# A change to a kernel

A Trainium2 kernel in Tile. Each change is traced through the code before it is run; then its result is given, and at the end why.

## The inputs

From the reference program:

~~~python
D_MODEL = 1024
BATCH = 1
SEQ = 2048
DEPTH = 1
DEC_BATCH = 1
DEC_SEQ = 32
PAST_LEN = 128
CHUNK = 64
WINDOW = 128
WINDOW_CHUNKS = WINDOW // CHUNK
N_HEADS = 8
N_KV_HEADS = 2
HEAD_DIM = 64
GROUP = N_HEADS // N_KV_HEADS
ATTN_DIM = N_HEADS * HEAD_DIM
KV_DIM = N_KV_HEADS * HEAD_DIM
CONV_DIM = 512
CONV_WIDTH = 3
PLE_DIM = 256
ROPE_THETA = 10000.0
EPS = 1e-6
NEG = -1e30
SPLIT_SIZES = (ATTN_DIM, KV_DIM, KV_DIM, ATTN_DIM, CONV_DIM, CONV_DIM, CONV_DIM, CONV_DIM, D_MODEL, D_MODEL)
IN_DIM = 2 * ATTN_DIM + 2 * KV_DIM + 4 * CONV_DIM + 2 * D_MODEL
kernel_name = "hybrid_swa_sink_shortconv_stream_step"
_drawn_inputs = setup_inputs
def setup_inputs(seed: int = 0) -> dict:
    key = jax.random.key(seed)
    ks = jax.random.split(key, 20)
    f32 = jnp.float32
    L = min(WINDOW, PAST_LEN)
    nrm = lambda k_, shape, s: jax.random.normal(k_, shape, f32) * s
    return {
        "x_prompt": nrm(ks[0], (BATCH, SEQ, D_MODEL), 1.0),
        "x_sample": nrm(ks[1], (DEC_BATCH, DEC_SEQ, D_MODEL), 1.0),
        "p_prompt": nrm(ks[2], (DEPTH, BATCH, SEQ, PLE_DIM), 1.0),
        "p_sample": nrm(ks[3], (DEPTH, DEC_BATCH, DEC_SEQ, PLE_DIM), 1.0),
        "cache_k": nrm(ks[4], (DEPTH, DEC_BATCH, L, N_KV_HEADS, HEAD_DIM), 1.0),
        "cache_v": nrm(ks[5], (DEPTH, DEC_BATCH, L, N_KV_HEADS, HEAD_DIM), 1.0),
        "state_conv": nrm(ks[6], (DEPTH, DEC_BATCH, CONV_WIDTH - 1, CONV_DIM), 1.0),
        "ln_g": 1.0 + nrm(ks[7], (DEPTH, D_MODEL), 0.05),
        "w_in": nrm(ks[8], (DEPTH, D_MODEL, IN_DIM), D_MODEL ** -0.5),
        "q_norm_g": 1.0 + nrm(ks[9], (DEPTH, HEAD_DIM), 0.05),
        "k_norm_g": 1.0 + nrm(ks[10], (DEPTH, HEAD_DIM), 0.05),
        "sink": nrm(ks[11], (DEPTH, N_HEADS), 0.5),
        "conv_w": nrm(ks[12], (DEPTH, CONV_WIDTH, CONV_DIM), CONV_WIDTH ** -0.5),
        "w_attn_out": nrm(ks[13], (DEPTH, ATTN_DIM, D_MODEL), ATTN_DIM ** -0.5),
        "w_conv_out": nrm(ks[14], (DEPTH, CONV_DIM, D_MODEL), CONV_DIM ** -0.5),
        "w_o": nrm(ks[15], (DEPTH, D_MODEL, D_MODEL), D_MODEL ** -0.5),
        "w_ple_gate": nrm(ks[16], (DEPTH, D_MODEL, D_MODEL), D_MODEL ** -0.5),
        "w_ple_proj": nrm(ks[17], (DEPTH, PLE_DIM, D_MODEL), PLE_DIM ** -0.5),
    }
def setup_inputs(seed=0):
    import zlib
    import numpy as np
    out = dict(_drawn_inputs(seed))
    spreads = {}
    factors = {'q_norm_g': 8.0, 'sink': 64.0}
    for name, (base, spread) in spreads.items():
        noise = np.random.default_rng([zlib.crc32(name.encode()), seed]).standard_normal(out[name].shape)
        drawn = base * np.exp(spread * noise) if base else spread * noise
        out[name] = __import__('jax').numpy.asarray(drawn.astype(out[name].dtype))
    for name, factor in factors.items():
        out[name] = (out[name] * factor).astype(out[name].dtype)
    return out
~~~

## The kernel

This version passes the check below. Parts that the changes do not touch are left out, as marked.

~~~python
from contextlib import ExitStack
import concourse.bass as bass
import concourse.tile as tile
from concourse import mybir
from concourse._compat import with_exitstack
F32 = mybir.dt.float32
F32R = mybir.dt.float32r
AF = mybir.ActivationFunctionType
ALU = mybir.AluOpType
AX = mybir.AxisListType
P = 128
D = 1024
TP = 2048
TS = 32
TT = TP + TS
KT = 8
HALVES = [(0, 512), (1024, 528)]
QM = 528
BLOCKS = [(0, 512), (512, 512), (1024, 528), (1552, 528)]
# ... lines 20 to 26 stand in the diff
AHEAD = 2
KP = 41
FIRST = 6
SECOND = 4
EPS = 1e-6
SCALE = 0.125
UQ, UGA, UC, UM, UY, UO, UPG, UPP = 0, 6, 10, 26, 42, 50, 58, 66
@with_exitstack
def tile_hybrid_stream_step(ctx: ExitStack, tc: tile.TileContext, x, xT, pT, wu, consts, rope, ckT, cv_dup,
                            ck_raw, cv_raw, yT, kpo, vpo, cpo, kso, vso, cso):
    nc = tc.nc
    add, sub, mul = ALU.add, ALU.subtract, ALU.mult
    const = ctx.enter_context(tc.tile_pool(name="const", bufs=1))
    wp = ctx.enter_context(tc.tile_pool(name="wp", bufs=WB))
    tp = ctx.enter_context(tc.tile_pool(name="tp", bufs=14))
    dram = ctx.enter_context(tc.tile_pool(name="dram", bufs=1, space=bass.MemoryType.DRAM))
    psp = ctx.enter_context(tc.tile_pool(name="psp", bufs=8, space=bass.MemoryType.PSUM))
# ... lines 44 to 46 left out
        return psp.tile([P, 512], F32, tag="ps", name=name)
    def tmp(name, dt=F32, cols=W):
        return tp.tile([P, cols], dt, tag="t", name=name)
    def scratch(name, cols=TT):
        return dram.tile([P, cols], F32, tag=name, name=name)
# ... lines 52 to 66 left out
    now, fin, seq, events = [0.0], [0.0], [0], []
    busy = {"V": 0.0, "S": 0.0, "G": 0.0, "Y": 0.0}
    live = {"ps": 0, "P": 0, "ph": 0, "qs": 0, "q": 0, "r": 0, "z": 0, "ga": 0, "tmp": 0, "wf": 0, "k": 0, "kx": 0, "v": 0}
    limit = {"ps": 8, "P": 2, "ph": 1, "qs": 1, "q": 1, "r": 1, "z": 1, "ga": 2, "tmp": 14, "wf": 8, "k": KP, "kx": 20, "v": NV // 2 - 1}
# ... lines 71 to 78 left out
    def cost(key, op, kw):
        if op == "dma_start":
            return 0.9 if kw.get("accum_op") is not None else 0.57 if key == "G" else 0.42
        n = size(kw["out"])
        if key == "T":
            return max(0.109, 0.00044 * n + 0.0064)
        if key == "S":
            return 0.2 + 0.00082 * n + (0.13 if kw.get("accum_out") is not None else 0.0)
        if key == "G":
            return 2.03 if kw.get("op") == ALU.pow else 0.35 + 0.0021 * n
# ... lines 89 to 91 left out
    class Engine:
        def __init__(self, key, engine):
            self.key, self.engine = key, engine
        def __getattr__(self, op):
            f = getattr(self.engine, op)
            def call(**kw):
                us = cost(self.key, op, kw)
                if self.key == "T":
                    now[0] += us
                    end = now[0]
                else:
                    busy[self.key] = end = max(busy[self.key], now[0]) + us
                if op == "dma_start":
                    if wire[0] is None:
                        end += 6.6 if kw.get("accum_op") is not None else 5.2
# ... lines 107 to 109 left out
                fin[0] = max(fin[0], end)
                return f(**kw)
            return call
    eV, eS, eG, eT, eY = [Engine(*x) for x in (("V", nc.vector), ("S", nc.scalar), ("G", nc.gpsimd), ("T", nc.tensor),
                                           ("Y", nc.sync))]
    def at(us, fn, need=None, rank=0):
        events.append((us, rank, seq[0], fn, need or {}))
# ... lines 117 to 120 left out
    def fits(need):
        return all(busy[n] <= now[0] + 0.35 if t == "@" else live[t] + n + (max(banks[0], floor[0]) if t == "ps" else 0) <= limit[t]
# ... lines 123 to 127 left out
    def go(g, us=None, need=None, rank=0):
        def step():
            fin[0] = now[0]
            try:
                need = next(g)
            except StopIteration:
                return
            if need is None:
                at(fin[0] - 0.1, step, None, rank)
            else:
                at(fin[0] + SEM, step, need, rank)
        at(now[0] if us is None else us, step, need, rank)
    def due():
        while True:
            for e in sorted((e for e in events if e[0] <= now[0]), key=order[0]):
                if fits(e[4]):
                    break
# ... lines 145 to 150 left out
    def idle(us=0.1):
        now[0] += us
        due()
    def restart():
        assert not events
        now[0], banks[0], wire[0] = 0.0, 0, None
        for x in (busy, live):
# ... lines 158 to 160 left out
    z_q = dram.tile([P, 6, TT], F32, tag="z_q", name="z_q")
    z_ga = dram.tile([P, 4, TT], F32, tag="z_ga", name="z_ga")
    z_at = dram.tile([P, 4, TT], F32, tag="z_at", name="z_at")
# ... lines 164 to 167 left out
    def split(hi, lo, src):
        nc.scalar.copy(out=hi, in_=src)
        nc.vector.tensor_tensor(out=lo, in0=src, in1=hi.bitcast(F32), op=sub)
    def split_half(hi, lo, src):
        nc.scalar.activation(out=hi, in_=src, func=AF.Copy, scale=0.5)
        nc.vector.scalar_tensor_tensor(out=lo, in0=src, scalar=0.5, in1=hi.bitcast(F32), op0=mul, op1=sub)
# ... lines 174 to 178 left out
    G = len(groups)
# ... lines 180 to 182 left out
    steps.append([(0, 0, 6)])
# ... lines 184 to 212 left out
    for i in range(G):
        steps += [[(0, i, 7)], [(0, i, 5)]]
        steps += [[(0, i + 1, 6)]] if i + 1 < G else [[seconds.pop(0)] for _ in range(2)]
        steps += [[(0, i, 3)], [(0, i, 4)]]
        while begun <= i + AHEAD and begun < G:
            steps += [[(0, begun, p)] for p in ((1,) if begun < FIRST + SECOND else (1, 2))]
            begun += 1
# ... lines 220 to 240 stand in the diff
    for s in steps:
        for s_ in s:
            key = ("s", *s_) if len(s_) == 3 else ("l", *s_[1:3], tile_of(s_[1], s_[3]))
            if key not in worder:
# ... lines 245 to 251 stand in the diff
    WS = {7: 0, 5: 1, 6: 2, 3: 3}
    raw_of, made, used = {}, [], [0]
    raws = [0]
    ahead, raws_ahead = [4], [2]
    def quad(name):
        return wp.tile([P, 4, P], F32, tag="wf", name=name, bufs=8)
    def load_quad(u, s, name):
        t = quad(name)
        nc.sync.dma_start(out=t, in_=wu[u, :, 4 * s:4 * s + 4, :])
        return t
    sums = {}
    def make_sums(g):
        _, _, u1, u2 = groups[g]
        a11, a21, a22, a12 = [load_quad(u, s, f"a{g}_{i}") for i, (u, s) in
                              enumerate(((u1, 0), (u2, 0), (u2, 1), (u1, 1)))]
        sc = quad(f"sc{g}")
        nc.vector.tensor_tensor(out=sc, in0=a11, in1=a21, op=add)
        nc.vector.tensor_tensor(out=a21, in0=a21, in1=a22, op=add)
        nc.vector.tensor_tensor(out=a11, in0=a11, in1=a21, op=add)
        nc.vector.tensor_tensor(out=a12, in0=a12, in1=a11, op=add)
# ... lines 272 to 288 stand in the diff
        if key[0] == "pp":
            return UPP + key[2] // 2, key[2] % 2
        if key[0] == "B" and key[4] not in WS:
            u = key[2] + key[3]
            return {1: (u, 0), 2: (u, 1), 4: (u + 4, 1)}[key[4]]
        return None
    def load_w(i):
        key = worder[i]
        if key[0] == "q":
            return load_quad(key[2], key[3], f"wr{i}")
        if key[0] == "pp":
# ... lines 300 to 302 left out
        _, h, g, p = key
        _, _, u1, u2 = groups[g]
        if p in (1, 2):
            return load_quad(u1, p - 1, f"wr{i}")
        if h == 0:
            if g not in sums:
                make_sums(g)
            return sums[g].pop(p)
# ... lines 311 to 313 left out
        nc.sync.dma_start(out=t, in_=wsum[g][:, WS[p]])
        return t
    quads_of = {}
    def load_second(g, p, name):
# ... lines 318 to 320 left out
        nc.sync.dma_start(out=t, in_=wsum[g][:, WS[3]])
        return t
    def load_set(gs, p, t, i):
# ... lines 324 to 326 left out
        elif len(gs) == 1:
            d[1] = quad(f"wr{i}")
            nc.gpsimd.tensor_tensor(out=d[1][:, 0:2], in0=d[0][:, 0::2], in1=d[0][:, 1::2], op=add)
        elif t == 1:
# ... lines 331 to 333 left out
            for o, v, w in ((d[1][:, 0:2], a[:, 0::2], b[:, 0::2]), (b[:, 0::2], b[:, 0::2], b[:, 1::2]),
                            (d[1][:, 2:4], a[:, 0::2], b[:, 0::2]), (d[3], a[:, 1::2], d[1][:, 2:4])):
                (nc.vector if p == 2 else nc.gpsimd).tensor_tensor(out=o, in0=v, in1=w, op=add)
            del d[0]
        return d[t] if t == 0 else d.pop(t)
    gone = [0]
    def prefetch(upto):
        upto = min(upto, len(worder))
        while len(made) < upto:
            i = len(made)
            while raws[0] < min(i + raws_ahead[0], len(worder)):
                raw_of[raws[0]] = load_w(raws[0])
                raws[0] += 1
            w = wp.tile([P, 2, 4, P], F32R, tag="w", name=f"w{i}")
            n = 2 if worder[i][0] == "l" and worder[i][3] == (3 if len(worder[i][1]) == 2 else 1) else 4
            split(w[:, 0, :n], w[:, 1, :n], raw_of.pop(i)[:, :n])
            made.append(w)
    def next_w(key):
        i = used[0]
        assert worder[i] == key, (worder[i], key)
        used[0] += 1
        prefetch(gone[0] + ahead[0])
        return made[i]
# ... lines 357 to 360 left out
    def row(name, dt=F32):
        return kp.tile([P, QM], dt, tag="k", name=name)
    def xrow(name, dt=F32):
        return xp.tile([P, QM], dt, tag="x", name=name)
    def pair(name, of=row):
        return of(f"{name}_h", F32R), of(f"{name}_l", F32R)
    def x_split(h, p, k, q, src):
        X[p, k] = pair(f"x{h}_{p}_{k}", xrow if p in (3, 4) or (p == 5 and (k >= 2 or h)) else row)
        split(X[p, k][0][:, :q], X[p, k][1][:, :q], src[:, :q])
    def rms_rows(name, q, mean):
        tiles = [(o, min(P, q - o)) for o in range(0, q, P)]
# ... lines 372 to 381 left out
        for i, (o, n) in enumerate(tiles):
            nc.tensor.transpose(out=rps[o // 512][:, o % 512:o % 512 + n], in_=dg[:n, i], identity=ident[:n, :n])
        nc.scalar.copy(out=rb[:, :min(q, 512)], in_=rps[0][:, :min(q, 512)])
        if q > 512:
            nc.scalar.copy(out=rb[:, 512:q], in_=rps[1][:, :q - 512])
        return rb
    def mean_of_tokens(name, t0):
        def mean(tiles, rs):
# ... lines 390 to 392 left out
            for i, (o, n) in enumerate(tiles):
# ... lines 394 to 397 left out
            nc.vector.scalar_tensor_tensor(out=rs[:, :m], in0=ms[:, 0, :m], scalar=EPS, in1=ms[:, 1, :m],
                                           op0=add, op1=add)
# ... lines 400 to 408 left out
    B, T = {}, {}
# ... lines 410 to 498 left out
    def consume(h, g, r, j, t, pss):
        kind, n, _, _ = groups[g]
# ... lines 501 to 597 left out
        ps = s.pop(b) if q in "BDC" else s[b]
# ... lines 599 to 629 left out
        elif groups[gs[0]][0] in ("Cu", "Bg"):
# ... lines 631 to 637 left out
    def run(todo):
# ... lines 639 to 645 left out
        for key in todo:
# ... lines 647 to 653 left out
        for (h, g, _), pss in zip(todo, banks):
# ... lines 655 to 657 left out
            def copy(name):
                t = tmp(f"{name}{h}_{g}")
                for ps, (c0, cn) in zip(pss, subs):
                    nc.scalar.copy(out=t[:, c0:c0 + cn], in_=ps[:, :cn])
                return t
# ... lines 663 to 715 left out
    def hilo0(h, lo, src, key, after=None):
        yield {"@": "S"}
        eS.copy(out=h, in_=src)
# ... lines 719 to 726 left out
        eY.dma_start(out=t[:, :512], in_=pT[k * P:(k + 1) * P, 512 * b:512 * b + 512])
# ... lines 728 to 732 left out
        eY.dma_start(out=raw, in_=wu[UPP + h // 2, :, 4 * (h % 2):4 * (h % 2) + 4, :])
# ... lines 734 to 737 left out
        eY.dma_start(out=cst, in_=consts)
# ... lines 739 to 742 left out
        eY.dma_start(out=v[:, :q0], in_=xT[k * P:(k + 1) * P, j * q0:(j + 1) * q0])
# ... lines 744 to 761 left out
        tiles = [(o, P) for o in range(0, q0, P)]
# ... lines 763 to 782 left out
        eS.copy(out=rb[:, :q0], in_=rps[:, :q0])
# ... lines 784 to 811 left out
        T[k] = xrow(f"T1_{k}")
# ... lines 813 to 831 left out
    def sums0():
# ... lines 833 to 837 left out
        sc = quad("sc0")
# ... lines 839 to 850 left out
        _, h, g, p = worder[i]
        t = quad(f"wr{i}")
        eY.dma_start(out=t, in_=wu[groups[g][2], :, 4 * (p - 1):4 * p, :])
# ... lines 854 to 864 left out
        eS.copy(out=w[:, 0], in_=src)
# ... lines 866 to 885 left out
    def wait0(keys, ps=0):
        n = 0
        while not all(k in have0 for k in keys) or live["ps"] + ps > 8:
# ... lines 889 to 895 left out
    def product0(bn):
        b, n = bn
        live["ps"] += 1
        ps = bank(f"pp{b}_{n}")
        for k in range(2):
            c = (2 * (n % 2) + k) * P
            w = [x[:, c:c + P] for x in wpp[n // 2]]
            for e, (a, r) in enumerate(((0, 0), (0, 1), (1, 0))):
# ... lines 904 to 909 left out
        go(evict0(b, n, ps), now[0] + SEM, {"tmp": 1, "@": "S"}, -1)
    def evict0(b, n, ps):
        t = tmp(f"pp{b}_{n}")
# ... lines 913 to 918 left out
    def step0(todo):
        p = todo[0][2]
        pss = []
        for key in todo:
# ... lines 923 to 927 left out
            pss.append(s["b" if p == 2 else "a"][0])
        i0 = used[0]
        used[0] += len(todo)
        for k in range(4):
            wait0([(p, k)])
            x = X[p, k]
            for j, ps in enumerate(pss):
                wait0([("w", i0 + j)])
                w = made[i0 + j]
                for e, (a, r) in enumerate(((0, 0), (0, 1), (1, 0))):
# ... lines 938 to 940 left out
        for j, key in enumerate(todo):
            free("w")
            early = p == 2 and key[1] >= FIRST
            go(after0(key, pss[j]), now[0] + SEM,
               {"k" if early else "tmp": 1, "@": "S"} if early or p in (1, 6) else {"@": "V"}, -1)
    def after0(key, ps):
        h, g, p = key
        s = st[h, g]
        if p in (1, 6):
            t = s["s1" if p == 1 else "u2"] = tmp(f"s{p}_{g}")
            eS.copy(out=t[:, :q0], in_=ps[:, :q0])
            return
        if g >= FIRST:
            s["s2"] = row(f"s2_0_{g}")
            eS.copy(out=s["s2"][:, :q0], in_=ps[:, :q0])
# ... lines 956 to 959 left out
        t = s.pop("s1")
        eV.tensor_tensor(out=t[:, :q0], in0=ps[:, :q0], in1=t[:, :q0], op=add)
# ... lines 962 to 964 left out
        kind, n = groups[g][:2]
        if kind == "z":
            eG.dma_start(out=z_q[:, n, :q0], in_=t[:, :q0])
        elif kind == "ga":
# ... lines 969 to 972 left out
            eV.scalar_tensor_tensor(out=th[:, :q0], in0=th[:, :q0], scalar=1.0, in1=t[:, :q0], op0=add, op1=mul)
# ... lines 974 to 984 left out
    with tc.manual_schedule():
        warm = row("warm")
# ... lines 987 to 990 left out
        now[0] = 0.9
        free("k")
        due()
        while fill and fill[0][0][0] == 0:
            wait0(fill[0][1])
            if fill and fill[0][0][0] == 0:
                product0(fill.pop(0)[0])
        for todo in steps[:NS - 1]:
            step0(todo)
        while fill:
            wait0(fill[0][1])
            if fill:
                product0(fill.pop(0)[0])
        step0(steps[NS - 1])
        while events or todo_loads:
            idle()
            if not (set(live) - {"w", "tmp", "ps", "k"} and events) and not todo_loads and not events:
                break
    raws[0] = len(made)
    ahead[0] = WB
    gone[0] = used[0]
    at_step = {x: i for i, todo in enumerate(steps) for x in todo}
    refills = {}
    pairs_ = [gs for gs in sets if len(gs) == 2]
    for p, at_ in ((2, (0, G - 1, 2)), (1, (1, pairs_[1], 2, "E")), (6, (1, pairs_[3], 2, "E")), (7, (1, pairs_[5], 2, "E")),
                 (5, (1, pairs_[7], 2, "E")), (3, (1, pairs_[9], 2, "E")), (4, (1, sets[0][1], 6))):
# ... lines 1017 to 1023 stand in the diff
            continue
        if todo[0][:2] == (0, 0) and todo[0][2] in (3, 4):
            make_x(todo[0][2])
        run(todo)
        if todo[0] == (1, G - 1, 6):
            conv_rows(0)
            conv_rows(1)
# ... lines 1031 to 1034 left out
        if todo[0] in sums_at:
            quad_sums(*sums_at[todo[0]])
# ... lines 1037 to 1054 left out
    VH, VL = atile([P, NV, P], "VH"), atile([P, NV, P], "VL")
# ... lines 1056 to 1062 left out
    def sink_attention(name, ng, lhs, krhs, cn, e_out, norm, keys, sk, done, last, lag):
        GG = 2 * ng
        SS = []
        for kv in range(2):
# ... lines 1067 to 1071 left out
            SS.append(s)
        if last:
            free("qs")
        yield {}
        for kv in range(2):
            eS.copy(out=SS[kv][:, :ng, cn:cn + 1], in_=sk[:, kv * ng:(kv + 1) * ng].unsqueeze(2))
# ... lines 1078 to 1102 left out
        fin[0] += lag
# ... lines 1104 to 1106 left out
        for q0 in range(0, len(keys), 512 // w):
            qs = keys[q0:q0 + 512 // w]
            pp = bank(f"PT_{name}_{q0}")
            for i, (ins, kp_, vh, vl) in enumerate(qs):
                for j, src in enumerate(ins):
                    eT.transpose(out=pp[:kp_, i * w + j * P:i * w + (j + 1) * P], in_=src, identity=ident)
# ... lines 1113 to 1116 left out
            while i < len(qs):
                e = i
                while e < len(qs) and qs[e][1] == qs[i][1]:
                    e += 1
                n = qs[i][1]
                parts.append((ph[:n, i * w:e * w], pl[:n, i * w:e * w], pp[:n, i * w:e * w]))
                i = e
            pts += [(ph[:n, i * w:(i + 1) * w], pl[:n, i * w:(i + 1) * w], vh[:n], vl[:n])
                    for i, (_, n, vh, vl) in enumerate(qs)]
        yield {}
        free("P")
        for h, _, src in parts:
            eS.copy(out=h, in_=src)
        yield {}
        for x, (h, lo, src) in enumerate(parts):
            if x:
                yield None
            eV.tensor_tensor(out=lo, in0=src, in1=h.bitcast(F32), op=sub)
# ... lines 1135 to 1149 left out
    def attention(e):
# ... lines 1151 to 1160 left out
        eY.dma_start(out=zq[:, :, :n], in_=z_q[:, 0:4, cols])
        zkv = tmp(f"zkv{b}_{i}", cols=256).rearrange("p (j c) -> p j c", j=2)
        eY.dma_start(out=zkv[:, :, :n], in_=z_q[:, 4:6, cols])
        cs = sm.tile([P, 2, 64], F32, tag="cs", name=f"cs{b}_{i}")
        eY.dma_start(out=cs[:n], in_=rope[cols])
# ... lines 1166 to 1176 left out
        fin[0] = now[0]
# ... lines 1178 to 1187 left out
        fin[0] = max(fin[0], ab_done)
# ... lines 1189 to 1203 left out
        for h, _, src in vs:
# ... lines 1205 to 1217 left out
        for h, lo, src in vs:
            eV.tensor_tensor(out=lo, in0=src, in1=h.bitcast(F32), op=sub)
        fin[0] = busy["V"]
# ... lines 1221 to 1225 left out
        fin[0] = max(pow_done, busy["V"])
# ... lines 1227 to 1251 left out
        qs = sm.tile([P, nch, 2, 4, ch], F32R, tag="qs", name=f"qs{b}_{i}", bufs=1)
        src = pqt.rearrange("p (j a) -> p j a", j=4)[:, :, :n].rearrange("p j (c t) -> p c j t", c=nch)
        half = [(slice(64 * kv, 64 * kv + 64), slice(64 - 64 * kv, 128 - 64 * kv), kv) for kv in range(2)]
        eS.copy(out=kh, in_=pk2)
        for r, _, kv in half:
# ... lines 1257 to 1268 left out
        atile_ = sm.tile([P, 4, P], F32, tag="at", name=f"at{b}_{i}")
# ... lines 1270 to 1289 left out
        def chunk(c):
            m = 8 * b + 2 * i + c
            lo = max(0, 2 - m)
            w0 = (2 * i + c) * 64
            E = sm.tile([P, 2, 2, 194], F32, tag="E", name=f"E{m}")
            Pb = sm.tile([P, 2, 3, 2, 64], F32, tag="P", name=f"P{m}")
# ... lines 1296 to 1326 left out
        while b not in ac_open:
# ... lines 1328 to 1330 left out
    ac_open = {0, 1}
# ... lines 1332 to 1334 left out
    def hilo(scale, h, lo, src, nt, key, release=None):
        h, lo, src = h[:, :nt], lo[:, :nt], src[:, :nt]
# ... lines 1337 to 1357 left out
        eS.copy(out=KSH[:, :, 0:P], in_=kc)
# ... lines 1359 to 1367 left out
    def load_rows(u, name, src, b):
        t0, nt = blk(b)[:2]
        u[name] = (row if name == "tk" else tmp)(f"{name}{b}_{u['n']}")
        eY.dma_start(out=u[name][:, :nt], in_=src[:, t0:t0 + nt])
    units = []
    def unit(b, n, name, ws_, act, loads, done):
        units.append(dict(b=b, n=n, kind=name, name=f"{name}{b}_{n}", w=ws_, act=act, loads=loads, done=done, got=0))
    def put(dst, t, b, then=None):
        t0, nt = blk(b)[:2]
        eY.dma_start(out=dst[:, t0:t0 + nt], in_=t[:, :nt])
# ... lines 1378 to 1381 left out
    def done_yB(u, ps, c0, cn, end):
        tb, b = u["tb"], u["b"]
        eV.scalar_tensor_tensor(out=tb[:, c0:c0 + cn], in0=tb[:, c0:c0 + cn], scalar=1.0, in1=ps[:, :cn],
                               op0=add, op1=mul)
        yield {}
        banks[0] -= 1
        if end:
            go(put(z_t[1][u["n"]], tb, b, drop()))
    def done_pp(u, ps, c0, cn, end):
        eS.mul(out=u["pp"][:, c0:c0 + cn], in_=ps[:, :cn], mul=0.5)
        yield {}
        banks[0] -= 1
        if end:
            go(put(z_pp[u["n"]], u["pp"], u["b"], drop()))
    mT, rT = {}, {}
    F, XB = {}, {}
    def done_yA(u, ps, c0, cn, end):
        b, n, tk = u["b"], u["n"], u["tk"]
        t0, nt = blk(b)[:2]
        eV.scalar_tensor_tensor(out=tk[:, c0:c0 + cn], in0=tk[:, c0:c0 + cn], scalar=1.0, in1=ps[:, :cn],
                               op0=add, op1=mul)
# ... lines 1403 to 1406 left out
        if "tc" in u:
            eV.tensor_tensor(out=tk[:, :nt], in0=tk[:, :nt], in1=u["tc"][:, :nt], op=add)
        else:
            eG.dma_start(out=tk[:, :nt], in_=z_t[1][n][:, t0:t0 + nt], accum_op=add)
# ... lines 1411 to 1413 left out
        F[b // 2, UO, n // 4, b % 2, n % 4] = tk
    def big_x(s, x, scale):
        m = blk(2 * s)[1]
        def wait(ps, k):
            while not all(("XB", s, x, v, k) in have for v in ps):
# ... lines 1419 to 1421 left out
        for p in BO[x]:
            for k in range(4):
                q = [(s, x, i, j, k) for i, j in {1: [(0, 0)], 2: [(1, 0)], 6: [(1, 1), (0, 1)], 4: [(1, 0)]}.get(p, [])]
                while not all(v in F for v in q):
                    yield {}
                yield from wait({6: (1,), 5: (7, 6) if x == UPG else (7, 6, 2), 4: (2, 6)}.get(p, ()), k)
                b11, b12, b21, b22 = [F.get((s, x, i, j, k)) for i in range(2) for j in range(2)]
# ... lines 1429 to 1431 left out
                elif p == 6:
# ... lines 1433 to 1436 left out
                elif p == 7:
                    src = b12
                elif p == 5:
                    src, release = b12, lambda: free("k")
                    neg(src, b11, b22)
                    if x == UO:
                        neg(b21, b11, b21)
                    yield {}
                    if x == UO:
                        free("k")
                elif p == 3:
                    src, release = b22, lambda: free("k")
                elif x == UO:
# ... lines 1450 to 1457 left out
                go(hilo(scale, *XB[s, x, p, k], src, m, ("XB", s, x, p, k), release))
                yield {}
    big = {(s, x, n): {} for s in range(2) for x in (UO, UPG) for n in range(4)}
    def big_done(u, pss):
# ... lines 1462 to 1465 left out
        def copy(t):
            for ps, c0, cn in pss:
                eS.copy(out=t[:, c0:c0 + cn], in_=ps[:, :cn])
            return t
        def combine_(o, t, op):
            for ps, c0, cn in pss:
                eV.tensor_tensor(out=o[:, c0:c0 + cn], in0=t[:, c0:c0 + cn], in1=ps[:, :cn], op=op)
        def drop_banks():
            banks[0] -= len(pss)
        while not all(("e", s, x, n, v) in have for v in BIG_AFTER.get((x, p), ())):
            yield {}
        end = None
# ... lines 1478 to 1485 stand in the diff
            t, c12 = row(f"c21_{name}"), g["c12"]
            g["c21"] = t
            for ps, c0, cn in pss:
                eV.scalar_tensor_tensor(out=t[:, c0:c0 + cn], in0=ps[:, :cn], scalar=-1.0, in1=c12[:, c0:c0 + cn],
                                       op0=mul, op1=sub)
        elif p == 5:
            t = (row if x == UO else tmp)(f"c22_{name}")
            combine_(t, g["c21"], sub)
            end = 1, 1, t, "tmp"
        elif p == 3:
            combine_(g["c12"], g["c12"], add)
            end = 0, 1, g["c12"], "k"
        else:
            combine_(g["c21"], g["c21"], sub)
# ... lines 1500 to 1506 stand in the diff
    def big_end(u, i, j, t, tag):
        s, x, n = u["s"], u["x"], u["n"]
        k = n + 4 * i
        t0, m = blk(2 * s + j)[:2]
        t, cols = t[:, :m], slice(t0, t0 + m)
        if x == UO:
            eG.dma_start(out=t, in_=xT[k * P:(k + 1) * P, cols], accum_op=add)
            yield {}
            eY.dma_start(out=z_r[k][:, cols], in_=t)
            yield {}
            F[s, UPG, i, j, n] = t
# ... lines 1518 to 1520 left out
        while u["got"] > now[0]:
            yield {}
        eV.scalar_tensor_tensor(out=t, in0=t, scalar=1.0, in1=u["pp"][:, :m], op0=add, op1=mul)
        if "rs" in u:
            eV.tensor_tensor(out=t, in0=t, in1=u["rs"][:, :m], op=add)
        yield {}
        free("tmp", 1 + ("rs" in u))
        if "rs" not in u:
            eG.dma_start(out=t, in_=z_r[k][:, cols], accum_op=add)
            yield {}
# ... lines 1531 to 1537 stand in the diff
    def big_unit(s, x, n, p):
        i, j = {1: (0, 0), 2: (0, 0), 7: (1, 1), 5: (1, 1), 3: (0, 1), 6: (1, 0), 4: (1, 0)}[p]
        loads = []
        if x == UPG and p in (5, 3, 2, 4):
            loads = [("pp", z_pp[n + 4 * i])]
            if s and (n == 3 and p in (2, 4) or p == 4):
                loads.append(("rs", z_r[n + 4 * i]))
        units.append(dict(b=2 * s + j, n=n, p=p, x=x, s=s, kind="B", name=f"b{s}{x}_{n}_{p}", w=[("B", s, x, n, p)],
                          act=[()] * 4, loads=loads, got=0))
    def run_big(u):
        s, x, n, p = u["s"], u["x"], u["n"], u["p"]
# ... lines 1549 to 1555 stand in the diff
        if fresh:
            pss = []
            for e, (c0, cn) in enumerate(subs):
                while banks[0] + live["ps"] >= 8:
                    idle()
                banks[0] += 1
                pss.append((bank(f"b{s}{x}_{n}_{p}_{e}"), c0, cn))
# ... lines 1563 to 1568 left out
        for y, (ps, c0, cn) in enumerate(pss):
            for k in range(4):
                while ("XB", s, x, p, k) not in have or w_ready.get(wi, 1e9) > now[0]:
                    idle()
                hi, lo = [v[:, k] for v in W2[wi]]
                xh, xl = XB[s, x, p, k]
                for e, (w, r) in enumerate(((hi, xh), (hi, xl), (lo, xh))):
                    while begin and begin[0][0] <= work[0]:
                        begin.pop(0)[1]()
                    eT.matmul(out=ps[:, :cn], lhsT=w, rhs=r[:, c0:c0 + cn], start=fresh and k == 0 and e == 0,
# ... lines 1579 to 1581 left out
                if n == 3 and y == len(pss) - 1:
                    free("k", 2)
                    free("kx", 2)
        w_over(wk)
        go(big_done(u, pss), now[0] + SEM, BIG_NEED.get((x, p)), -1)
        floor[0] = 2
    def unit_of(kind, b, n):
# ... lines 1589 to 1595 stand in the diff
    for x in plan:
        if x[0] == "B":
            big_unit(*x[1:])
        else:
            unit_of(*x)
    def operand(key):
        return {"yc": lambda b, k: yc[b, k], "p": lambda b, k: prow[b][k], "ac": lambda b, k: acs[b][k]}[key[0]](*key[1:])
    prow = {}
    def split_rows(scale, pr, src, key, b):
        t0, nt = blk(b)[:2]
        t = tmp(f"{key[0]}f{key[1]}_{key[2]}")
        eY.dma_start(out=t[:, :nt], in_=src[:, t0:t0 + nt])
        yield {"k": 2}
        go(hilo(scale, *pr(), t, nt, key, drop()))
# ... lines 1610 to 1615 left out
    def load_p(b):
        for k in range(2):
            go(split_rows(1.0, lambda k=k: p_pair(b, k), pT[k * P:(k + 1) * P], ("p", b, k), b), now[0] + k,
               {"tmp": 1})
    def load_conv(b):
        for c in range(4):
            go(split_rows(0.5, lambda c=c: conv_pair(b, c), z_y[c], ("yc", b, c), b), now[0] + c, {"tmp": 1})
    for b in range(3):
        have.update({("yc", b, c): True for c in range(4)})
    widx = {}
# ... lines 1626 to 1633 stand in the diff
            assert worder[i] == key, (worder[i], key)
            used[0] += 1
            widx[key] = i
        return widx[key]
    def w_over(key):
        widx.pop(key)
        def give():
            room["w"] += 1
        at(now[0] + 0.5, give, None, -4)
    def split_w(i):
        room["w"] -= 1
        w = wp.tile([P, 2, 4, P], F32R, tag="w", name=f"w{i}")
        W2[i] = h, lo = w[:, 0], w[:, 1]
        src = raw_of.pop(i)
        eS.copy(out=h, in_=src)
        yield {}
        eV.tensor_tensor(out=lo, in0=src, in1=h.bitcast(F32), op=sub)
        yield {}
        w_ready[i] = now[0]
        room["wf"] += 1
    x_at, load_at = [0], [0]
    LEAD, LOOK = 2, 11
    def next_loads():
        while load_at[0] < min(x_at[0] + LEAD + 1, len(units)):
            u = units[load_at[0]]
            in_k = sum(name == "tk" for name, _ in u["loads"])
            if not fits({"tmp": len(u["loads"]) - in_k, "k": in_k}) or busy["Y"] > now[0] + 0.5:
                break
            for name, src in u["loads"]:
                take({"k" if name == "tk" else "tmp": 1})
                if src is None:
                    u[name] = tmp(f"{name}{u['b']}_{u['n']}")
                else:
                    fin[0] = 0.0
                    load_rows(u, name, src, u["b"])
                    u["got"] = max(u["got"], fin[0])
            u["loaded"] = True
# ... lines 1671 to 1694 stand in the diff
        due()
        for x, u in enumerate(units):
            x_at[0] = x
            b = u["b"]
            subs = blk(b)[2]
            n = len(u["act"])
            while not u.get("loaded"):
                idle()
            if u["kind"] == "B":
                run_big(u)
                continue
            for j, (c0, cn) in enumerate(subs):
                while banks[0] + live["ps"] >= 8:
# ... lines 1708 to 1710 left out
                for i, key in enumerate(u["act"]):
                    wk = u["w"][i // 4]
                    wi = w_of(wk, u)
                    while key not in have or w_ready.get(wi, 1e9) > now[0]:
                        idle()
                    k = i % 4 + (2 * (u["n"] % 2) if wk[0] == "pp" else 0)
                    hi, lo = [v[:, k] for v in W2[wi]]
                    a = operand(key)
                    for e, (w, r) in enumerate(((hi, a[0]), (hi, a[1]), (lo, a[0]))):
                        while begin and begin[0][0] <= work[0]:
                            begin.pop(0)[1]()
# ... lines 1722 to 1727 left out
                go(u["done"](u, ps, c0, cn, j == len(subs) - 1), max(now[0] + SEM, u["got"]), None, -1)
            kind = u["kind"]
            if kind == "pp":
                free("k", 4 if u["n"] == 7 else 0)
            elif u["n"] == (NA[b] if kind == "yA" else range(8))[-1]:
                free("k", 8)
        while events:
            idle(0.5)
    T, t = {}, 0.0
    for u in units:
        T[u["name"]] = t
# ... lines 1739 to 1745 stand in the diff
        begin.append((t, lambda e=e: go(attention(e), None, {"z": 1, "tmp": 2})))
# ... lines 1747 to 1753 stand in the diff
            yield from big_x(s, UPG, 1.0)
    begin.append((T["yA0_4"], lambda: go(big_rows())))
    begin.append((T[f"yA1_{NA[1][0]}"], lambda: go(load_cache(), None, {"tmp": 2})))
    begin.sort(key=lambda x: x[0])
    pump[0] = next_loads
    with tc.manual_schedule():
# ... lines 1760 to 1762 left out
def _units(w_in, w_a, w_b, w_o, w_pg, w_pp):
    import numpy as np
    def unit(w):
        return w.reshape(8, P, P).transpose(1, 0, 2)
    def heads(base):
        return [np.r_[base + 64 * j:base + 64 * j + 64, base + 64 * (4 + j):base + 64 * (4 + j) + 64] for j in range(4)]
    q0, k0, v0, ga0, b0, c0, u0, gc0, ma0, mb0 = 0, 512, 640, 768, 1280, 1792, 2304, 2816, 3328, 4352
    cols = heads(q0) + [np.r_[o:o + P] for o in (k0, v0)] + heads(ga0)
    for c in range(4):
        cols += [np.r_[o + c * P:o + (c + 1) * P] for o in (c0, u0, b0, gc0)]
    cols += [np.r_[o + n * P:o + (n + 1) * P] for o in (ma0, mb0) for n in range(8)]
    us = [unit(w_in[:, c]) for c in cols]
    wy = np.concatenate([w_a[np.concatenate(heads(0))], w_b], axis=0)
    for w in (wy, w_o, w_pg):
        us += [unit(w[:, n * P:(n + 1) * P]) for n in range(8)]
    pp = w_pp.reshape(2, P, 8, P).transpose(1, 2, 0, 3).reshape(P, 2, 8, P)
    us += [pp[:, 0], pp[:, 1]]
    return np.ascontiguousarray(np.stack(us))
def kernel(**inputs):
# ... lines 1782 to 1799 left out
    consts = np.concatenate([
        np.eye(P, dtype=f),
        np.broadcast_to(np.concatenate([a["q_norm_g"][0], a["k_norm_g"][0]])[None], (P, P)),
        a["ln_g"][0].reshape(KT, P).T,
        np.repeat(sink.reshape(4, 2).T, 64, axis=0),
        np.repeat(sink.reshape(2, 4).T, 32, axis=0),
# ... lines 1806 to 1808 left out
    arr = {
        "consts": consts,
        "x": xt,
        "xT": xt.T,
        "pT": pt.T,
        "wu": _units(a["w_in"][0], a["w_attn_out"][0], a["w_conv_out"][0], a["w_o"][0], a["w_ple_gate"][0], a["w_ple_proj"][0]),
# ... lines 1815 to 1823 left out
    for name, v in arr.items():
        v = np.ascontiguousarray(v)
        arrays["in_" + name] = v
        args[name] = nc.dram_tensor("in_" + name, v.shape, mybir.dt.from_np(v.dtype), kind="ExternalInput").ap()
    for name, s in outs.items():
        args[name] = nc.dram_tensor("out_" + name, s, F32, kind="ExternalOutput").ap()
# ... lines 1830 to 1833 left out
    y = np.ascontiguousarray(g["yT"].T)
# ... lines 1835 to 1839 left out
~~~

## The check

Each version is built for the chip and then run in the instruction-level simulator with its race detector on. The run must end, and the outputs must be finite and agree with the reference within bounds. A version can fail by a data race, a semaphore race, a deadlock, NaN or inf, wrong values, a read of memory that it has not written, or a refusal by the build. The simulator fills memory that was never written with NaN and refuses most reads of bytes that still belong to an earlier tile. Tile gives a tile its slot at its first write; tiles of one tag take their slots in the order in which the code first writes them, while other ready work may be reordered; a deadlock over slots is found when the kernel is built. The race detector takes semaphore waits and drains, with what follows from them, as order. Queue order serves between TensorE's matmuls and transposes, except in the row-tile case below; on another engine it does not order a compute instruction's write after an earlier compute instruction's read, whatever the distance. It also counts as data races, when nothing orders them, two engines on one PSUM bank and 32-partition quadrant, reads included; two matmuls from different row tiles of one tiling mode into one bank and quadrant; and two Pool instructions in which different Q7 cores both read or both write the same 16 partitions, the cores being counted from each operand's start partition. A wait on an engine's compute instruction covers its earlier compute instructions. Most reads of SBUF or PSUM bytes last written under another tensor's name are refused, padding included.

## Change 1, to the kernel above

~~~diff
--- before.py
+++ after.py
@@ -20,7 +20,7 @@
 T3 = 1536
 TILES = [(P * i, P) for i in range(12)] + [(T3, TS)] + [(T3 + TS + P * i, P) for i in range(4)]
 W = 532
-NV = 10
+NV = 8
 NC = 2 * P + 34
 WB = 5
 WARM = 5
@@ -220,21 +220,25 @@
     steps += [[x] for x in seconds + rest]
     NB = len(BLOCKS)
     BO = {UO: (2, 1, 6, 7, 5, 3, 4), UPG: (1, 6, 7, 5, 3, 2, 4)}
-    NA = {0: (4, 5, 6, 7, 0, 1, 2, 3), 1: (0, 4, 1, 5, 2, 6, 3, 7), 2: (4, 5, 6, 7, 0, 1, 2, 3), 3: (4, 5, 6, 7, 0, 1, 2, 3)}
+    NA = [((4, 5, 6, 7, 0, 1, 2, 3), (0, 4, 1, 5, 2, 6, 3, 7))[b % 2] for b in range(NB)]
     def products_of(s_, x):
         def pairs_of(p, r):
             return [("B", s_, x, n, v) for e in (0, 2) for v in (p, r) for n in (e, e + 1)]
         out = {p: [("B", s_, x, n, p) for n in range(4)] for p in (2, 7, 4)}
-        out[1], out[5] = pairs_of(1, 6), pairs_of(5, 3)
+        out[5] = pairs_of(5, 3)
+        if x == UPG:
+            out[1] = pairs_of(1, 6)
+        else:
+            out.update({p: [("B", s_, x, n, p) for n in range(4)] for p in (1, 6)})
         return [v for p in BO[x] if p in out for v in out[p]]
     plan = [("yB", b, n) for n in range(2) for b in range(3)] + [("yB", 3, n) for n in range(2)]
     plan += [("yB", b, n) for n in range(2, 8) for b in range(4)]
     plan += [("pp", 2, n) for n in range(8)] + [("yA", 0, n) for n in NA[0]]
-    first = products_of(0, UO)
-    plan += first[:4] + [("pp", 3, n) for n in range(8)] + [("yA", 1, n) for n in NA[1]] + first[4:]
+    first, second = products_of(0, UO), products_of(1, UO)
+    plan += first[:8] + [("pp", 3, n) for n in range(8)] + [("yA", 1, n) for n in NA[1]] + first[8:]
     plan += products_of(0, UPG)
-    plan += [("yA", b, n) for n in NA[2] for b in (2, 3)]
-    plan += products_of(1, UO) + products_of(1, UPG)
+    plan += [("yA", 2, n) for n in NA[2]] + second[:8] + [("yA", 3, n) for n in NA[3]] + second[8:]
+    plan += products_of(1, UPG)
     def tile_of(gs, q):
         return "AB GF DE C".split().index(next(x for x in "AB GF DE C".split() if q in x)) if len(gs) == 2 else q == "C"
     worder = []
@@ -245,7 +249,7 @@
                 worder.append(key)
     for kind, b, n, *p in plan:
         key = {"B": (kind, b, n, *p), "yB": ("q", 0, UY + n, 1), "pp": ("pp", b, n // 2),
-               "yA": ("q", min(b, 2), UY + n, 0)}[kind]
+               "yA": ("q", b, UY + n, 0)}[kind]
         if key not in worder:
             worder.append(key)
     wsum = {g: dram.tile([P, 4, 4, P], F32, tag=f"ws{g}", name=f"ws{g}") for g in range(G)}
@@ -272,17 +276,20 @@
         sums[g] = {7: sc, 5: a21, 6: a11, 3: a12, 4: a22}
         for p, i in WS.items():
             nc.gpsimd.dma_start(out=wsum[g][:, i], in_=sums[g][p])
-    quad_sum = {(x, n): dram.tile([P, 4, 4, P], F32, tag=f"qs{x}_{n}", name=f"qs{x}_{n}") for x in (UO, UPG) for n in range(4)}
+    quad_sum = {(x, n): dram.tile([P, 4, 2, 4 * P], F32, tag=f"qs{x}_{n}", name=f"qs{x}_{n}") for x in (UO, UPG) for n in range(4)}
     def quad_sums(x, n):
         t = {}
         for name, u, e in (("a11", n, 0), ("a21", n + 4, 0), ("a22", n + 4, 1), ("a12", n, 1)):
-            t[name] = tmp(f"{name}_{x}_{n}")[:, :512].rearrange("p (a b) -> p a b", a=4)
-            nc.sync.dma_start(out=t[name], in_=wu[x + u, :, 4 * e:4 * e + 4, :])
-        t["sc"] = tmp(f"sc_{x}_{n}")[:, :512].rearrange("p (a b) -> p a b", a=4)
+            t[name] = tmp(f"{name}_{x}_{n}")[:, :512]
+            nc.sync.dma_start(out=t[name].rearrange("p (a b) -> p a b", a=4), in_=wu[x + u, :, 4 * e:4 * e + 4, :])
+        t["sc"] = tmp(f"sc_{x}_{n}")[:, :512]
         for o, v, w in (("sc", "a11", "a21"), ("a21", "a21", "a22"), ("a11", "a11", "a21"), ("a12", "a12", "a11")):
             nc.vector.tensor_tensor(out=t[o], in0=t[v], in1=t[w], op=add)
         for p, o in ((7, "sc"), (5, "a21"), (6, "a11"), (3, "a12")):
-            nc.gpsimd.dma_start(out=quad_sum[x, n][:, WS[p]], in_=t[o])
+            h, lo = tmp(f"qh{p}_{x}_{n}", F32R)[:, :512], t[o].bitcast(F32R)
+            split(h, lo, t[o])
+            nc.gpsimd.dma_start(out=quad_sum[x, n][:, WS[p], 0], in_=h.bitcast(F32))
+            nc.gpsimd.dma_start(out=quad_sum[x, n][:, WS[p], 1], in_=t[o])
     def raw_key(key):
         if key[0] == "q":
             return key[2:]
@@ -1017,7 +1024,7 @@
         refills[at_step[at_]] = p
     after = {at_step[1, pairs_[9], 2, "C"]: sets[0]}
     after.update({at_step[1, sets[i - 1][-1], 5]: sets[i] for i in range(1, len(sets))})
-    sums_at = {(0, 1 + 2 * n + e, 6): (x, n) for n in range(4) for e, x in enumerate((UO, UPG))}
+    sums_at = {(0, 3 + 2 * (n + 4 * e), 6): (x, n) for n in range(4) for e, x in enumerate((UO, UPG))}
     prep = [at_step[0, g, 7] for g in range(7, G)]
     for i, todo in enumerate(steps):
         if i < NS:
@@ -1478,8 +1485,12 @@
         if p == (2 if x == UO else 1):
             g["c11"] = copy((tmp if x == UO else row)(f"c11_{name}"))
         elif p in (1, 2):
+            if x == UO:
+                g["c12"] = copy(row(f"c12_{name}"))
             combine_(g["c11"], g["c11"], add)
             end = 0, 0, g["c11"], "k"
+        elif p == 6 and x == UO:
+            combine_(g["c12"], g["c12"], add)
         elif p == 6:
             g["c12"] = copy(row(f"c12_{name}"))
         elif p == 7:
@@ -1500,7 +1511,7 @@
             end = 1, 0, g["c21"], "k"
         yield {}
         have["e", s, x, n, p] = True
-        if p not in (1, 5):
+        if p != 5 and (p != 1 or x == UO):
             drop_banks()
         if end:
             go(big_end(u, *end), None, None, -1)
@@ -1531,7 +1542,7 @@
         eY.dma_start(out=yT[k * P:(k + 1) * P, cols], in_=t)
         yield {}
         free(tag)
-    BIG_NEED = {(UO, 2): {"tmp": 1}, (UO, 6): {"k": 1}, (UO, 7): {"k": 1}, (UO, 5): {"k": 1},
+    BIG_NEED = {(UO, 2): {"tmp": 1}, (UO, 1): {"k": 1}, (UO, 7): {"k": 1}, (UO, 5): {"k": 1},
                 (UPG, 1): {"k": 1}, (UPG, 6): {"k": 1}, (UPG, 7): {"k": 1}, (UPG, 5): {"tmp": 1}}
     BIG_AFTER = {(UO, 1): (2,), (UO, 6): (1,), (UO, 7): (6,), (UO, 5): (7,), (UO, 3): (5,), (UO, 4): (5,),
                  (UPG, 6): (1,), (UPG, 7): (6,), (UPG, 5): (7,), (UPG, 3): (5,), (UPG, 2): (1,), (UPG, 4): (5,)}
@@ -1549,7 +1560,7 @@
         g = big[s, x, n]
         subs = blk(2 * s)[2]
         floor[0] = 3 * len(subs)
-        fresh = p not in (6, 3)
+        fresh = p != 3 and (p != 6 or x == UO)
         if not fresh:
             while ("e", s, x, n, {6: 1, 3: 5}[p]) not in have:
                 idle()
@@ -1589,7 +1600,7 @@
         if kind == "yB":
             unit(b, n, "yB", [("q", 0, UY + n, 1)], [("yc", b, c) for c in range(4)], [("tb", z_t[1][n])], done_yB)
         elif kind == "yA":
-            unit(b, n, "yA", [("q", min(b, 2), UY + n, 0)], [("ac", b, j) for j in range(4)],
+            unit(b, n, "yA", [("q", b, UY + n, 0)], [("ac", b, j) for j in range(4)],
                  [("tk", z_t[0][n])] + ([("tc", z_t[1][n])] if n in NA[b][-2:] else []), done_yA)
         else:
             unit(b, n, "pp", [("pp", b, n // 2)], [("p", b, k) for k in range(2)], [("pp", None)], done_pp)
@@ -1626,8 +1637,8 @@
     W2 = {i: (made[i][:, 0], made[i][:, 1]) for i in range(used[0], len(made))}
     w_ready = {i: 0.5 for i in W2}
     room = {"w": WB - len(W2), "wf": 8}
-    n_load, to_split, landed = [raws[0]], list(range(len(made), raws[0])), {i: 3.0 for i in range(raws[0])}
-    room["wf"] -= len(to_split)
+    n_load, n_split, landed = [raws[0]], [len(made)], {i: 3.0 for i in range(raws[0])}
+    room["wf"] -= raws[0] - len(made)
     def w_of(key, u):
         if key not in widx:
             i = used[0]
@@ -1671,24 +1682,36 @@
             load_at[0] += 1
         while n_load[0] < min(len(worder), used[0] + LOOK) and busy["Y"] < now[0] + 0.5:
             i = n_load[0]
-            key = worder[i]
+            if not raw_key(worder[i]):
+                n_load[0] += 1
+                continue
             fin[0] = 0.0
             if room["wf"] < 1:
                 break
             room["wf"] -= 1
             t = quad(f"wr{i}")
-            if raw_key(key):
-                uu, e = raw_key(key)
-                eY.dma_start(out=t, in_=wu[uu, :, 4 * e:4 * e + 4, :])
-            else:
-                eY.dma_start(out=t, in_=quad_sum[key[2:4]][:, WS[key[4]]])
+            uu, e = raw_key(worder[i])
+            eY.dma_start(out=t, in_=wu[uu, :, 4 * e:4 * e + 4, :])
             raw_of[i] = t
             landed[i] = fin[0] + 0.5
-            to_split.append(i)
             n_load[0] += 1
-        if to_split and landed[to_split[0]] <= now[0] and room["w"] > 0 and busy["S"] < now[0] + (
-                0.3 if to_split[0] > used[0] + 2 else 1.5):
-            go(split_w(to_split.pop(0)))
+        while n_split[0] < len(worder) and room["w"] > 0:
+            i = n_split[0]
+            key = worder[i]
+            if raw_key(key):
+                if landed.get(i, 1e9) > now[0] or busy["S"] >= now[0] + (0.3 if i > used[0] + 2 else 1.5):
+                    break
+                go(split_w(i))
+            else:
+                if busy["Y"] >= now[0] + 0.5:
+                    break
+                room["w"] -= 1
+                w = wp.tile([P, 2, 4, P], F32R, tag="w", name=f"w{i}")
+                W2[i] = w[:, 0], w[:, 1]
+                fin[0] = 0.0
+                eY.dma_start(out=w.bitcast(F32).rearrange("p a b c -> p a (b c)"), in_=quad_sum[key[2:4]][:, WS[key[4]]])
+                w_ready[i] = fin[0] + 0.5
+            n_split[0] += 1
     work = [0.0]
     last_use = {k: x for x, u in enumerate(units) for k in u["w"]}
     def run_units():
@@ -1739,7 +1762,7 @@
         t += 3 * len(u["act"]) * sum(0.00044 * cn + 0.0064 for _, cn in blk(u["b"])[2])
     GAP = 7.0
     begin = []
-    e1, e2 = T[f"yA1_{NA[1][0]}"], T[f"b0{UPG}_0_2"]
+    e1, e2 = T[f"yA1_{NA[1][0]}"], T[f"yA2_{NA[2][0]}"]
     left.update({0: 4, 1: 4, 2: 5, 3: 5})
     for e in range(len(TILES)):
         t = 11 * e if e < 8 else e1 - 30 + (e2 - e1) * (e - 8) / 9
@@ -1747,7 +1770,8 @@
     begin.append((T["yB0_6"], lambda: load_p(2)))
     begin.append((T[f"yA0_{NA[0][4]}"], lambda: load_p(3)))
     begin.append((T["yB0_0"], lambda: load_conv(3)))
-    begin.append((T[f"b0{UPG}_0_2"], lambda: ac_open.update((2, 3))))
+    begin.append((T[f"b0{UPG}_0_2"], lambda: ac_open.add(2)))
+    begin.append((T[f"b1{UO}_0_2"], lambda: ac_open.add(3)))
     def big_rows():
         for s in range(2):
             yield from big_x(s, UO, 0.5)
~~~

### Trace

1. Hunks in order.
 - `NV` 10 to 8: VH and VL become [P, 8, P]; limit "v" goes from 4 to 3.
 - `NA`, `products_of`, `plan`: for UO, products 1 and 6 are no longer paired; yA2 and yA3 are separated.
 - `worder`: the yA key takes b instead of `min(b, 2)`.
 - `quad_sum`: DRAM tiles become [P, 4, 2, 512]; `quad_sums` splits the sums and stores high and low parts; tag "t" gains four F32R tiles per call.
 - `sums_at`: calls move to groups 3 to 17.
 - `big_done`, `BIG_NEED`, `run_big`: UO product 6 gets fresh PSUM banks, and c12 starts at product 1.
 - `unit_of`: the yA key follows.
 - `n_split` replaces `to_split`. `next_loads` loads raw quads, splits them in a `while`, and loads presplit weights straight into tag "w", which has 5 slots (`WB = 5`).
 - Attention timing and `ac_open` times move.

2. `NV`. Does a V row get reused too early? The limit is derived as `NV // 2 - 1` = 3, so it follows NV. The indexing of VH and VL stands in lines left out, so nothing is concluded here.

3. Plan. Operand X for product 6 needs F (1,1) and (0,1), which are rows of the odd block. Products 2 and 1 need only (1,0) and (0,0). `first[:8]` is four 2s and four 1s, placed before yA1; 6 comes after it. `second[:8]` sits between yA2 and yA3 in the same way. Product 3 is paired with 5 through `pairs_of(5, 3)` and product 4 has its own list, so all 28 UO products appear once. The dependencies are served.

4. Keys. yA for b = 2 and b = 3 are now different worder entries. `worder` and `unit_of` both use b, so the assertion `worder[i] == key` holds. `raw_key` returns `key[2:]` = (UY+n, 0), the correct quad.

5. `quad_sums`. All four sums are formed before any split. `split(h, lo, t[o])` has ScalarE read t[o], then VectorE overwrites it in place with t[o] - h. Is that overwrite ordered after the ScalarE read? VectorE also reads h, which that copy writes, so it waits for the copy. In and out addresses are equal, not shifted, so the two-port hazard for shifted overlap does not arise. Peak "t" use inside the call: five tiles before; a22 dies after the second sum, and h7 can use its slot. h7 dies after its DMA, so later h tiles can follow within five slots. Live tiles of the surrounding groups are mostly in omitted lines.

6. DMA legality. h is bitcast to F32 going out, and w is bitcast to F32 on the way back, so neither is a casting DMA; the Trainium skill's DMA page makes a float32r destination a cast, allowed only from GpSimd. Shapes are [P, 512] on the write and [P, 2, 512] on the read, 4096 bytes per partition, which is exactly w's 2*4*128*4. The values read are the stored high and low parts.

7. `sums_at`. The values 3 + 2*(n + 4*e) give 3, 5, 7, 9 for UO and 11, 13, 15, 17 for UPG. The 42 units before UY form 21 groups when paired, and `steps` contains `[(0, i + 1, 6)]` for every i + 1 < G. Group 17 exists, so all eight sums are written before `run_units`.

8. UO arithmetic. Product 1: c12 = M1, c11 += M1, then `p != 5 and (p != 1 or x == UO)` drops its banks. Product 6: fresh is True, c12 += M6, banks dropped. The old value was M1 + M6 in PSUM, so the result agrees. `BIG_NEED` moves the "k" row to product 1 where it is created. For UPG, 1 keeps its banks and 6 drops them, as `fresh` requires. This closes.

9. Pump, splitting branch. The loop is `while n_split[0] < len(worder) and room["w"] > 0:`. For a raw key it does `go(split_w(i))`, then `n_split[0] += 1`. Who lowers room? `room["w"] -= 1` is the first line of the generator `split_w`. `go` does not advance the generator; it only calls `at(now[0] ..., step, need, rank)`, whose printed line is `events.append(...)`. The generator first runs when `due` later picks the event. So does anything stop the loop after one split? `room["w"]` is unchanged, and so is `busy["S"]`, since `eS.copy` sits in the generator too. Only `landed.get(i, 1e9) > now[0]`, a sum key or the end of worder changes from one trip to the next. The former code had one `if` per call, so one event per pump.

10. First trips. Take the case where `made` has filled the ring: call its weights w0 to w4, room 0. The plan starts yB n 0 on b 0, 1, 2, then n 1 on b 0, 1, 2, then b 3 n 0 and b 3 n 1. w0 is over after the seventh unit, tens of microseconds in at about 3 us per unit. By then two weights are used, loads reach used + 11 = 13, and the eight "wf" quads hold w5 to w12, all landed. `w_over` gives room 1. The next pump call passes `room["w"] > 0` on trip 1 (w5), trip 2 (w6), and so on to w12 if `busy["S"]` is low. Those keys are yB quads, all raw. Eight events are queued against one free slot. `go(split_w(...))` carries no need, so every event fits, and room ends at -7.

11. Does room at -7 merely stall? Each event creates a tile of tag "w" and issues `eS.copy(out=h, in_=src)`. w5 takes w0's slot. w6 needs w1's slot, still to be read by b 3 n 1. w7 needs w2's slot, to be read by four later yB units. w10 needs w5's slot, meaning all matmuls on w5 must finish. `tc.manual_schedule()` keeps each engine's instructions in the order written, so everything issued later on ScalarE stands behind the copy of w10.

12. Follow the cycle. The copy of w10 on ScalarE waits for w5's matmuls. The low part `eV.tensor_tensor(out=lo, in0=src, in1=h...)` for w10 waits for that copy and is issued on VectorE a few modelled microseconds later. w5's matmuls stand behind w1 to w4's units, each needing a PSUM bank. `done_yB` evicts those banks by `eV.scalar_tensor_tensor`, issued on VectorE after the blocked low part as the emission clock advances. Eight banks cannot hold the roughly sixteen units in between. So PE waits for VectorE, VectorE for ScalarE, ScalarE for PE. Attention, begun about every 11 us, adds another loop: its PE work needs ScalarE copies issued behind w10's. The emission model does not see this, since `w_ready` uses its own clock.

13. Correction to step 10: the initial counts depend on `used` and `made` at entry, partly hidden. With `busy["S"]` low, the multiple starts need only one free slot and several landed quads, which LOOK = 11 against WB = 5 produces repeatedly. A start with room above zero reaches the same over-commitment. Where `due` calls the pump is left out, but the loop multiplies splits inside one call.

14. The presplit branch lowers room at once, yet it can also create a sum's tile before queued raw splits create theirs, reversing slot order. That adds to the same fault.

15. Weighing. Arithmetic, keys, DMA shapes and the sum locations close. The over-commitment of tag "w" is met early in the yB phase and produces a slot cycle that no engine can leave. The forecast is a deadlock, most likely found at build. What remains open is the omitted event code and slot pressure in "t".

Verdict before the run: it deadlocks (chance of passing: 14 in 100).

### Result

The version deadlocked.

~~~text
DeadlockException: Deadlock detected!
Tile w364_10569 (needed by I-10570, InstTensorCopy from kernel.py::111) is waiting for a slot of tag 'w' of pool 'wp' (bufs=5); all of that tag's slots are held by w359_10181, w360_10197, w361_10267, w362_10565, w363_10567.
Tile yB3_2_1_10696 (needed by I-10697, InstMatmult from kernel.py::111) is waiting for a slot of tag 'ps' of pool 'psp' (bufs=8); all of that tag's slots are held by pkv0_2_10645, pq0_2_10640, pqt0_0_10497, yB0_2_0_10563, yB1_2_0_10605, yB2_2_0_10633, yB2_2_1_10660, yB3_2_0_10674.
If the tiles on a line above must be live at the same time, raise bufs= for their tag or give some of them another tag.
  line 1854, in kernel: with tile.TileContext(nc, schedule_with_timeline_sim=True) as tc:
~~~

## Trying a fix

Steps 9 to 11 found it: w364's copy, I-10570, wants a sixth slot while w359 to w363 hold all five, and yB3_2_1 waits behind eight occupied "ps" banks. A repair must reserve `room["w"]` before queuing each split, as the presplit branch already does.

~~~diff
--- before.py
+++ after.py
@@ -1653,5 +1653,4 @@
         at(now[0] + 0.5, give, None, -4)
     def split_w(i):
-        room["w"] -= 1
         w = wp.tile([P, 2, 4, P], F32R, tag="w", name=f"w{i}")
         W2[i] = h, lo = w[:, 0], w[:, 1]
@@ -1702,4 +1701,5 @@
                 if landed.get(i, 1e9) > now[0] or busy["S"] >= now[0] + (0.3 if i > used[0] + 2 else 1.5):
                     break
+                room["w"] -= 1
                 go(split_w(i))
             else:
~~~

Each queued split now lowers the room before the loop tests it again, so splits and presplit loads together never exceed the slots given back by `w_over`. A queued split may still write after a later presplit load, but both then have a slot reserved. The remaining risks are the first use of the presplit path, the new attention and `ac_open` times, and PSUM or row pressure that the early stop hid. Passing is likely. Chance of passing: 77 in 100.

The patched version passed the check.

The run confirms that reserving the slot before queuing cures the fault for the check; the patched version was not run on a chip. It gives up only the surplus splits, keeps the loop and the presplit path, and needs no other printed place mended. The forecast's "never exceed the slots given back by `w_over`" leaves out the initial `WB - len(W2)`, which is room too. The moved attention and `ac_open` times were not tested alone. The forecast's "must reserve" is too strong: the printed code before the change queued at most one split per pass and passed with the late decrement.

## Why change 1 failed

The rule comes from the code: where a loop starts jobs as long as a slot is free and nothing else bounds the starts, each start must be counted before the loop tests the counter again. The calls of the pump stand in left-out lines, but the printed loop alone can queue several splits. Before the change, an `if` started at most one split per pass, so the late decrement in `split_w` did not let one pass start several. The message confirms the slot shortage; likely the blocked copy sits on ScalarE ahead of work that would free banks, an edge it does not name.

On a chip. The build stops while the instructions are being ordered, so no program exists and nothing reaches a chip.

The trace in hindsight. Steps 9 and 11 decided it. Step 9's list of what changes from one trip to the next leaves out the bound on `busy["S"]`: it tightens from 1.5 to 0.3 once `i > used[0] + 2`, so a loop can also end there.

Step 10's "By then two weights are used" agrees with `plan`, which runs yB n 0 and n 1 on b 0, 1, 2, then `("yB", 3, n)`, but its example of w5 to w12 as one burst is a guess, since the first units' state stands in left-out lines. Its "Those keys are yB quads" is false under its own numbering: yB has eight weights, w0 to w7, and pp and yA keys follow, though all of them are raw.

Step 12's "roughly sixteen units in between" is an estimate: with w0 as the weight of yB n 0, `plan` has thirteen units after the seventh and before the first on w5, and four on w5 itself. The message shows a shorter wait than the one through w10: the unit that lacks a bank is yB3_2_1, of n 2, and three of the eight banks are held by `pkv0_2`, `pq0_2` and `pqt0_0`, with five held by units of n 2. The step's closing edges are inferred.

Step 5's open doubt on "t" and step 2's on `NV` are settled for the simulator by the patched version, which keeps both. Step 14's order reversal does not depend on the late decrement: the patched version still queues a raw split and can create a sum's tile before it, and it passed, so the step's claim that this adds to the fault is not borne out.

To carry over. When an `if` that starts one deferred job becomes a `while` over a resource counter, check that the counter falls in the loop itself and not only in the deferred body, or that something else bounds the starts.
